# A change to a kernel

A Trainium2 kernel in raw Bass. Each change is traced through the code before it is run; then its result is given, and at the end why.

## The inputs

From the reference program:

~~~python
D_MODEL = 1024
BATCH = 1
SEQ = 512
DEPTH = 1
HEAD_DIM = 64
H_NSA = 4
H_DIL = 6
H_SB = 6
DIL_PAIRS = ((128, 1), (512, 4), (2048, 16))
N_DIL_GROUPS = len(DIL_PAIRS)
H_PER_DIL = H_DIL // N_DIL_GROUPS
CMP_LEN = 32
CMP_STRIDE = 16
CMP_HIDDEN = 128
SEL_BLOCK = 64
SEL_TOPK = 16
WIN_NSA = 512
Q_BLOCK = 128
D_FF = 4 * D_MODEL
N_SOFTMAX_HEADS = H_NSA + H_DIL
RMS_EPS = 1e-6
NEG_INF = -1e30
FORCE_BONUS = 1e4
NSA_Q_W = H_NSA * HEAD_DIM
NSA_KV_W = 6 * HEAD_DIM
NSA_GATE_W = 3 * H_NSA
DIL_W = 3 * H_DIL * HEAD_DIM
SB_W = 3 * H_SB * HEAD_DIM
D_PROJ = NSA_Q_W + NSA_KV_W + NSA_GATE_W + DIL_W + SB_W
PROJ_SPLITS = (NSA_Q_W, NSA_Q_W + NSA_KV_W, NSA_Q_W + NSA_KV_W + NSA_GATE_W,
               NSA_Q_W + NSA_KV_W + NSA_GATE_W + DIL_W)
D_CAT = (H_NSA + H_PER_DIL + H_SB) * HEAD_DIM
DEPTH_2 = 2
CHUNK = 64
N_MIXERS = 2
RWKV_HEAD = 64
RWKV_HEADS = D_MODEL // RWKV_HEAD
DECAY_LORA = 64
AAA_LORA = 64
MV_LORA = 32
GATE_LORA = 160
GN_EPS = 64e-5
CONV_WIDTH = 31
def setup_inputs(seed=0):
    out = dict(first_inputs(seed))
    for name, value in second_inputs(seed + 1).items():
        if name != "x":
            out[name + "_2"] = value
    return out
def setup_inputs(seed=0):
    import zlib
    import numpy as np
    out = dict(_drawn_inputs(seed))
    spreads = {}
    factors = {'norm_mix': 3.493,
     'qk_gain_nsa': 8.0,
     'qk_gain_dil': 8.0,
     'cmp_pe': 2.995,
     'mem_norm_g_2': 8.0,
     'norm_xattn_g_2': 8.0,
     'rwkv_w1_2': 3.434,
     'rwkv_w2_2': 3.43,
     'rwkv_ln_g_2': 3.316,
     'rwkv_ln_b_2': 8.0,
     'conv_b_in_2': 7.59,
     'conv_dw_b_2': 4.285,
     'conv_ln_g_2': 2.875,
     'conv_ln_b_2': 8.0,
     'conv_b_out_2': 5.16}
    for name, (base, spread) in spreads.items():
        noise = np.random.default_rng([zlib.crc32(name.encode()), seed]).standard_normal(out[name].shape)
        drawn = base * np.exp(spread * noise) if base else spread * noise
        out[name] = jnp.asarray(drawn.astype(out[name].dtype))
    for name, factor in factors.items():
        out[name] = (out[name] * factor).astype(out[name].dtype)
    return out
~~~

## The kernel

This version passes the check below. Parts that the changes do not touch are left out, as marked.

~~~python
from contextlib import ExitStack
import numpy as np
import concourse.bass as bass
from concourse import mybir
F32 = mybir.dt.float32
F32R = mybir.dt.float32r
ACT = mybir.ActivationFunctionType
ALU = mybir.AluOpType
AX = mybir.AxisListType
P = 128
T = 512
D = 1024
KD = D // P
HD = 64
NB = T // P
MEM = 256
RING = 4
# ... lines 18 to 21 left out
NEG = -1e30
T_Q, T_CMP, T_KSEL, T_KWIN, T_V, T_DQ, T_DK, T_DV, T_SQ, T_SK, T_SV = 0, 2, 3, 4, 5, 6, 9, 12, 15, 18, 21
N_PROJ = 24
V_TILES = [T_V, T_DV, T_DV + 1, T_DV + 2, T_SV, T_SV + 1, T_SV + 2]
START = 0
F1 = 4096
# ... lines 28 to 34 stand in the diff
             ("cb_in", 16), ("cdw", 8 * TAPS), ("cdw_b", 8), ("cln_g", 8), ("cln_b", 8), ("cb_out", 8),
             ("fdw0", 44 * 3), ("fdw1", 44 * 3), ("gains", 6)]
VEC = {}
_at = 0
for _n, _s in VEC_SIZES:
    VEC[_n] = _at
    _at += _s
N_VEC = _at
HEAD_TILES = 10
WIDE = P
CONST_SIZES = [("ident", 128), ("blockones", 128), ("negtri", 128), ("m4", 512), ("cum", 130), ("eye", 64), ("own", 2 * HEAD_TILES - 2 + WIDE),
# ... lines 46 to 57 left out
        self.sem = nc.alloc_semaphore(name)
# ... lines 59 to 63 left out
        self.sem, self.base = signal.sem, signal.base
    def __call__(self, n):
        return self.base + n
class Arena:
    def __init__(self, k, start):
        self.k, self.at = k, start
    def tile(self, name, *shape, dtype=F32):
        self.k.tiles += 1
        t = self.k.nc.alloc_sbuf_tensor_at(f"{name}_{self.k.tiles}", [P, *shape], dtype, offset=self.at)
        self.at += 4 * int(np.prod(shape))
        return t
    def split(self, name, *shape):
        return Halves(self.tile(f"{name}_hi", *shape, dtype=F32R), self.tile(f"{name}_lo", *shape, dtype=F32R))
# ... lines 77 to 83 left out
    def tile(self, name, shape, dtype):
        self.tiles += 1
        return self.nc.sbuf_tensor(f"{name}_{self.tiles}", shape, dtype)
# ... lines 87 to 92 left out
    def marks(self, *names):
        self.sig(*names)
        out = [Mark(self.signals[n]) for n in names]
        return out if len(out) > 1 else out[0]
    def advance(self, count, *names):
        for n in names:
            self.signals[n].base += count
# ... lines 100 to 115 left out
        self.hi = stack.enter_context(k.tile(f"{name}_hi", [P, *shape], F32R))
        self.lo = stack.enter_context(k.tile(f"{name}_lo", [P, *shape], F32R))
class Halves:
    def __init__(self, hi, lo):
        self.hi, self.lo = hi, lo
def as_float(t):
    return t.bitcast(F32)
class Start:
# ... lines 124 to 131 left out
        self.vecs, self.consts, self.made = k.marks("vecs_landed", "consts_landed", "made")
        self.marks = k.marks("squared", "squares_added", "ahead_hi", "ahead_lo")
        self.free, self.used, self.hi, self.lo = k.sig("bank_free", "chunk_used", "weights_hi", "weights_lo")
        self.hi, self.lo = k.marks("weights_hi", "weights_lo")
# ... lines 136 to 142 left out
    def sync(self, sp):
        k = self.k
        for m in range(KD):
            sp.dma_start(k.x[:, m, :], self.a["x"][:, m, :]).then_inc(self.landed[m].sem, 16)
            if m % 2:
                n = m // 2
                sp.dma_start(k.raw[:, n, :], k.wall[k.first + n]).then_inc(self.slots[n].sem, 16)
    def tensor(self, pe):
        pe.wait_ge(self.made.sem, self.made(2 + len(self.EPS)))
    def scalar(self, act):
        k = self.k
        sq, ac, hi, lo = self.marks
        act.dma_start(k.vecs[:, :], self.a["vecs"]).then_inc(self.vecs.sem, 16)
        act.dma_start(k.consts[:, :], self.a["consts"][:, 0:N_KEEP]).then_inc(self.consts.sem, 16)
        act.wait_ge(self.vecs.sem, self.vecs(16))
        for m in range(KD):
            act.wait_ge(self.landed[m].sem, self.landed[m](16))
            act.activation(self.hs.hi[:, m, :], k.x[:, m, :], ACT.Copy, scale=k.vec("norm_mix", m)).then_inc(hi.sem, 1)
# ... lines 161 to 163 left out
            if m in (1, 3):
                n = m // 2
                act.wait_ge(self.slots[n].sem, self.slots[n](16))
                act.activation(k.w.hi[:, n, :], k.raw[:, n, :], ACT.Copy).then_inc(self.hi.sem, 1)
        act.wait_ge(self.consts.sem, self.consts(16))
        act.wait_ge(self.made.sem, self.made(2 + len(self.EPS)))
    def vector(self, v):
        k = self.k
        sq, ac, hi, lo = self.marks
# ... lines 173 to 178 left out
        v.wait_ge(self.vecs.sem, self.vecs(16))
        def rest(m):
            v.wait_ge(hi.sem, hi(m + 1))
            v.scalar_tensor_tensor(self.hs.lo[:, m, :], k.x[:, m, :], k.vec("norm_mix", m), as_float(self.hs.hi[:, m, :]),
                                   ALU.mult, ALU.subtract).then_inc(lo.sem, 1)
# ... lines 184 to 192 left out
        sq, ac, hi, lo = self.marks
# ... lines 194 to 201 left out
def open_ring(k, arena, n_chunks):
    rests = Arena(k, arena.at)
    k.raw, k.w = arena.tile("raw", RING, 1024), Halves(arena.tile("w_hi", RING, 1024, dtype=F32R), None)
    k.w.lo = rests.tile("w_lo", RING, 1024, dtype=F32R)
# ... lines 206 to 226 left out
class Linear:
    def __init__(self, k, m_tiles, kt, src, act=None, vector=None, pool=None, width=T, feed=None, unroll=False,
                 norm=False, bank=0, ready=None, prev=None, fill=None, release=False, middle=None, packed=False, held=0, early=0):
        self.held, self.early = held, early
        self.k, self.kt, self.src, self.act, self.evict, self.pool = k, kt, src, act, vector, pool
        self.width, self.feed, self.norm, self.bank, self.ready, self.unroll = width, feed, norm, bank, ready, unroll
        self.prev, self.fill, self.middle = prev, fill, middle
# ... lines 234 to 237 left out
        self.marks = k.marks("chunk_used", "bank_free", "weights_hi", "weights_lo", "fed")
# ... lines 239 to 247 left out
        self.raw, self.w, self.slots = k.raw, k.w, k.slots()
# ... lines 249 to 251 left out
        self.summed = k.marks("tile_summed")
# ... lines 253 to 258 left out
    def sync(self, sp):
        used, free, hi_r, lo_r, fed = self.marks
        lead = self.lead
        def load(i, j):
# ... lines 263 to 270 left out
            sp.dma_start(self.raw[:, s, :], source).then_inc(self.slots[s].sem, 16)
# ... lines 272 to 277 left out
    def tensor(self, pe):
        k, src, kt, per, width = self.k, self.src, self.kt, self.per, self.width
        used, free, hi_r, lo_r, fed = self.marks
        summed, root, inverse, added = self.norm_marks
# ... lines 282 to 304 left out
        for i in range(self.n_groups) if by_tile else passes(
# ... lines 306 to 320 left out
            for j in range(4):
# ... lines 322 to 339 left out
                if self.norm and first_group and j == 0:
                    pe.wait_ge(added.sem, added(0))
                    pe.matmul(k.ps[:, other, :], k.ones[:, :], k.squares[:, :], start=True, stop=True
                              ).then_inc(summed.sem, 1)
    def through(self, m):
        return self.kt + self.early if self.early and m == 0 else (m + 1) * self.kt
    def packed_tile(self, pe, m, out, first, last):
        kt, src, width, early = self.kt, self.src, self.width, self.early
        used, lo_r = self.marks[0], self.marks[3]
        for q in range(first, last):
# ... lines 350 to 364 left out
            elif q == kt - 1:
                mm.then_inc(self.summed.sem, 1)
    def split_hi(self, e, i, n):
        used, free, hi_r, lo_r, fed = self.marks
# ... lines 369 to 372 left out
        e.activation(self.w.hi[:, s, :], self.raw[:, s, :], ACT.Copy).then_inc(hi_r.sem, 1)
    def split_lo(self, e, i, n):
        used, free, hi_r, lo_r, fed = self.marks
# ... lines 376 to 380 left out
    def wait_summed(self, e, m):
        used, through = self.marks[0], self.through(m)
        if through % 8 == 0:
            e.wait_ge(used.sem, used(through // 8))
        else:
            e.wait_ge(self.summed.sem, self.summed(sum(1 for t in range(m + 1) if self.through(t) % 8)))
# ... lines 387 to 398 left out
    def scalar(self, e):
        k, per = self.k, self.per
        used, free, hi_r, lo_r, fed = self.marks
        summed, root, inverse, added = self.norm_marks
# ... lines 403 to 409 left out
        if self.norm:
            self.split_step(0, 0, step)
            self.split_step(0, 1, step)
            e.wait_ge(summed.sem, summed(1))
# ... lines 414 to 427 left out
        used, free, hi_r, lo_r, fed = self.marks
# ... lines 429 to 445 left out
    def vector(self, e):
        k = self.k
        summed, root, inverse, added = self.norm_marks
# ... lines 449 to 458 left out
def run(k, *stages):
    with k.nc.Block() as block:
        @block.sync
        def _(sp):
# ... lines 463 to 465 left out
        def _(pe):
# ... lines 467 to 469 left out
        def _(act):
# ... lines 471 to 473 left out
        def _(g):
# ... lines 475 to 477 left out
        def _(v):
# ... lines 479 to 486 left out
def copy_out(k, out, scale=1.0, width=T):
    used, free = k.marks("chunk_used", "bank_free")
    def act(e, i, j):
        e.wait_ge(used.sem, used(i * 4 + (j + 1)))
        e.activation(dyn(out, i * 4 + j)[:, 0:width], k.ps[:, j, 0:width], ACT.Copy, scale=scale).then_inc(free.sem, 1)
    return act
class ClosingTile:
# ... lines 494 to 521 left out
    def sums(self, pe, h):
        product, added, squared, summed, root, inverse, spread = self.closing
# ... lines 524 to 527 left out
        mm.then_inc(summed.sem, 1)
    def spreads(self, pe, h):
        k, (product, added, squared, summed, root, inverse, spread) = self.k, self.closing
# ... lines 531 to 534 left out
    def tile(self, pe):
        k, last = self.k, self.last
        pe.wait_ge(last.evicted.sem, last.evicted(KD - 4 + RING))
        self.side(pe, 0, {})
        pe.wait_ge(last.added.sem, last.added(KD - 1))
        for b in range(4):
            pe.matmul(k.ps[:, 4 + b, 0:1], k.squares[:, b * P:(b + 1) * P], k.ones[:, 0:1], start=True, stop=False)
        pe.wait_ge(last.evicted.sem, last.evicted(KD - 1 + RING))
        self.side(pe, 1, {4: lambda pe: self.sums(pe, 0), 8: lambda pe: self.spreads(pe, 0)})
        self.sums(pe, 1)
        self.spreads(pe, 1)
    def squares(self, act):
        k, (product, added, squared, summed, root, inverse, spread) = self.k, self.closing
        act.wait_ge(self.last.added.sem, self.last.added(KD - 2))
        for h in range(2):
            act.wait_ge(added.sem, added(h + 1))
            act.activation(self.last.squared[:, 1, self.SIDES[h]], k.x[:, KD - 1, self.SIDES[h]], ACT.Square).then_inc(squared.sem, 1)
            act.wait_ge(summed.sem, summed(h + 1))
# ... lines 553 to 576 left out
def residual(k, kt, src, tmp, per=1, bias=None, squares=True, gain=None, feed=None, early=None, bank=0, ready=None, prev=None,
             packed=False, fill=None, closing=False, interleaved=0):
    used, free, sq, ac = k.marks("chunk_used", "bank_free", "squared", "squares_added")
    hi_r, lo_r = k.marks("ahead_hi", "ahead_lo")
    sqt, ahead = tmp.squared, k.ahead
    def rest(e, m):
        e.wait_ge(hi_r.sem, hi_r(m + 1))
        e.scalar_tensor_tensor(ahead.lo[:, m, :], k.x[:, m, :], k.vec(gain, m), as_float(ahead.hi[:, m, :]), ALU.mult,
                               ALU.subtract).then_inc(lo_r.sem, 1)
# ... lines 586 to 604 left out
    def act(e, i, j):
# ... lines 606 to 616 left out
        e.activation(ahead.hi[:, m, :], k.x[:, m, :], ACT.Copy, scale=k.vec(gain, m)).then_inc(hi_r.sem, 1)
# ... lines 618 to 638 left out
class Heads:
# ... lines 640 to 646 left out
    def __init__(self, k, a, pj, start, kc, vc, top, pr_at):
# ... lines 648 to 661 left out
        self.raw = start.sq[:, :, :].rearrange("p a t -> p (a t)")[:, 0:32 * N_CMP].rearrange("p (j n) -> p j n", n=N_CMP)
# ... lines 663 to 667 left out
        self.rt, self.stacked = roots.tile("hn_rt", T), roots.tile("hn_hi", T, dtype=F32R)
# ... lines 669 to 693 left out
        at = self.pr[:, self.TILES[n][0], :].rearrange("p (b t) -> p b t", b=NB)
# ... lines 695 to 699 left out
        for half in range(2):
# ... lines 701 to 777 left out
    def keys(self, v):
# ... lines 779 to 809 left out
    def turn(self, pe, i):
# ... lines 811 to 819 left out
    def turned(self, act, i):
# ... lines 821 to 823 left out
class Projection:
# ... lines 825 to 830 left out
    def __init__(self, k, a, st, pr, vt, gates, cat, hs, pieces):
# ... lines 832 to 834 left out
        self.sp, self.at, self.gw, self.valid = tile("sb_sp", 1280), tile("sb_at", 1280), tile("gates_w", KD, 12), \
            tile("valid", 1)
        self.parts, self.negs = Split(st, k, "sb_parts", 1280), st.enter_context(k.tile("negs", [P, 2, P], F32R))
        self.used, self.free, self.inverse = k.marks("chunk_used", "bank_free", "inverse")
# ... lines 839 to 848 left out
    def linear(self, hs, ready):
        return Linear(self.k, N_PROJ, KD, hs, act=self.in_scalar, vector=self.in_vector, pool=self.in_pool,
                      fill=self.in_tensor, unroll=True, norm=True, ready=ready, middle=self.amid)
# ... lines 852 to 857 left out
    def in_tensor(self, pe, t):
# ... lines 859 to 863 left out
        h, part = self.step(t)
# ... lines 865 to 899 left out
        h, part = self.step(t)
# ... lines 901 to 925 left out
        h, part = self.step(t)
# ... lines 927 to 963 left out
        h, part = self.step(4 * i + j)
# ... lines 965 to 979 left out
    def turn(self, pe, i):
# ... lines 981 to 984 left out
    def turned(self, act, i):
# ... lines 986 to 1031 left out
        for n, part in enumerate((self.parts.hi, self.parts.lo)):
# ... lines 1033 to 1110 left out
class Softmax:
    NM, L, W, E, NMM, EL = range(6)
# ... lines 1113 to 1124 left out
        free = Arena(k, start.hs_at)
# ... lines 1126 to 1131 left out
        self.part = Linear(k, KD, 3, Halves(pj.cat.hi[:, 3:6, :], pj.cat.lo[:, 3:6, :]), packed=True, unroll=True)
# ... lines 1133 to 1147 left out
    def at(self, qb, u):
        if qb:
            return self.k.ps[:, (qb * self.U + u) % 4, 0:self.width(u, qb)]
        bank, c = (1, 2, 0, 3, 1, 2)[u // 8 * 2 + u % 2], u % 8 // 2 * P
        return self.k.ps[:, bank, c:c + self.width(u, qb)]
    def sync(self, sp):
        self.part.sync(sp)
    def tensor(self, pe):
        k, pr, vt, kc, vc, units = self.k, self.pr, self.vt, self.kc, self.vc, self.units
        U, part, probs, width, between, pt = self.U, self.part, self.probs, self.width, self.between, self.pt
        added, projected = self.part.marks[1], self.pj.free
        sc, bi, scaled, scaled_v, tr = k.sig("scores", "biased", "scaled_by_pool", "scaled_by_vector", "transposed")
# ... lines 1160 to 1164 left out
        def scores(qb, u):
            g = qb * U + u
            qt, half, key = units[u][:3]
# ... lines 1168 to 1180 left out
            keys = kc[o:o + 64, 0:w_] if key is None else pr[o:o + 64, key, 0:w_]
            pe.matmul(self.at(qb, u), pr[o:o + 64, qt, qb * P:(qb + 1) * P], keys,
                      start=True, stop=True).then_inc(sc.sem, 1)
        def turn(qb, u):
# ... lines 1185 to 1243 left out
        U, part, probs, stats, width, between = self.U, self.part, self.probs, self.stats, self.width, self.between
        added, NM = self.part.marks[1], self.NM
        sc, bi, ex, wt, scaled = k.sig("scores", "biased", "exps", "weights", "scaled_by_pool")
        scaled_v, tr, oh, oe, sm = k.sig("scaled_by_vector", "transposed", "mixer_out_hi", "mixer_out", "small_steps")
# ... lines 1248 to 1312 left out
    def scalar(self, act):
        k, cat, units, U, part, probs = self.k, self.cat, self.units, self.U, self.part, self.probs
        stats, width, pt, NM, L, E = self.stats, self.width, self.pt, self.NM, self.L, self.E
        NMM = self.NMM
        bi, ex, tr, pt_r, pv = k.sig("biased", "exps", "transposed", "transposed_out", "pv_done")
# ... lines 1318 to 1323 left out
        def merged(qb):
            act.wait_ge(sm.sem, sm(5 * qb + 1))
            for j in range(2):
                act.activation(stats(qb, E)[:, j:6:2], stats(qb, NM)[:, 12 + j:18:2], ACT.Exp,
                               scale=-1.0, bias=stats(qb, NMM)[:, j:j + 1]).then_inc(mg.sem, 1)
# ... lines 1329 to 1360 left out
    def gpsimd(self, gp):
        k, U, part, probs, stats, W = self.k, self.U, self.part, self.probs, self.stats, self.W
# ... lines 1363 to 1381 left out
def first_block(k, a):
    nc = k.nc
    with ExitStack() as outer:
# ... lines 1385 to 1410 left out
        room = Arena(k, low + 128 * 1024)
        tmp = Scratch(room.tile("sqr", 2, T))
        with nc.Block() as block:
            @block.vector
            def _(v):
# ... lines 1416 to 1424 left out
def mlp(k, room, hid, tmp, ready, early):
    half = F1 // P // 2
# ... lines 1427 to 1429 left out
        used, free, whole_r, hi, lo = k.marks("chunk_used", "bank_free", "hidden_whole", "hidden_hi", "hidden_lo")
        def act(e, i, j, free=free, hi=hi):
# ... lines 1432 to 1445 left out
        stages.append(Linear(k, half, KD, k.ahead, act=act, vector=vector, norm=(n == 0), bank=4, prev=KD,
                             ready=ready if n == 0 else None))
# ... lines 1448 to 1450 left out
        stages.append(residual(k, half, hid, tmp, per=2, squares=(n == 1), ready=made, prev=half, early=early if n else None))
    return stages
class Feed:
    def __init__(self, rec, i, whole, before=None):
        self.k, self.rec, self.i, self.whole, self.before = rec.k, rec, i, whole, before
        self.n = whole.shape[1]
        self.marks = rec.k.marks("mix_based", "mix_made", "fed_hi", "fed")
# ... lines 1458 to 1460 left out
        based, made, hi, fed = self.marks
# ... lines 1462 to 1467 left out
        based, made, hi, fed = self.marks
# ... lines 1469 to 1473 left out
        based, made, hi, fed = self.marks
# ... lines 1475 to 1479 left out
        based, made, hi, fed = self.marks
# ... lines 1481 to 1483 left out
class MixInputs:
# ... lines 1485 to 1488 left out
        self.marks = k.marks("summed", "root", "inverse", "squares_added")
# ... lines 1490 to 1494 left out
    def tensor(self, pe):
        k, rec = self.k, self.rec
        summed, root, inverse, added = self.marks
# ... lines 1498 to 1509 left out
    def scalar(self, act):
        k, rec = self.k, self.rec
        summed, root, inverse, added = self.marks
# ... lines 1513 to 1539 left out
    def vector(self, v):
        k, rec = self.k, self.rec
        summed, root, inverse, added = self.marks
# ... lines 1543 to 1579 left out
class Recurrence:
    C = 8
    L = 64
    ORDER = (0, 4, 1, 5, 2, 6, 3, 7)
    def __init__(self, k, a, low):
        self.k, self.a = k, a
        at = lambda kb: Arena(k, low + 1024 * kb)
# ... lines 1587 to 1597 left out
        self.inner_a, self.rt = Arena(k, k.root_at).tile("inner_a", T, dtype=F32R), Arena(k, k.root_at).tile("kk_rt", T)
# ... lines 1599 to 1604 left out
        s.at = rates.at
# ... lines 1606 to 1618 left out
        self.W, self.Q, self.S = late.tile("W", NB, 2, 64), late.tile("Q", NB, 2, 64), late.tile("S", self.C, 64)
        self.turned = (self.q1, self.q2), (late.tile("blocks4", 32, 32), late.tile("blocks5", 32, 32))
# ... lines 1621 to 1637 left out
    def half(self, hh):
# ... lines 1639 to 1648 left out
    def build(self):
        k = self.k
        used, self.free = k.marks("chunk_used", "bank_free")
# ... lines 1652 to 1654 left out
        keys = Linear(k, KD, KD, self.xs, act=self.keys_scalar, vector=self.keys_vector, ready=self.feed_k.handed,
                      fill=self.keys_tensor, release=True, unroll=True)
# ... lines 1657 to 1662 left out
        values = Linear(k, KD, KD, self.xs, act=self.values_scalar, vector=self.values_vector, middle=self.values_middle, ready=self.feed_v.handed,
                        fill=self.values_tensor, unroll=True)
# ... lines 1665 to 1689 left out
    def keys_tensor(self, pe, t):
        k, wait, done = self.k, self.wait, self.done
# ... lines 1692 to 1711 left out
    def keys_scalar(self, act, i, j):
        k, wait, done = self.k, self.wait, self.done
# ... lines 1714 to 1719 left out
        act.activation(self.sq[:, t % 2, :], k.ps[:, j, :], ACT.Square, scale=k.vec("k_k", t)).then_inc(self.k_free.sem, 1)
# ... lines 1721 to 1779 left out
        k, wait, done = self.k, self.wait, self.done
# ... lines 1781 to 1788 left out
        k, wait, done = self.k, self.wait, self.done
# ... lines 1790 to 1802 left out
        wait, done = self.wait, self.done
# ... lines 1804 to 1807 left out
        wait, done = self.wait, self.done
# ... lines 1809 to 1829 left out
        k, wait, done = self.k, self.wait, self.done
# ... lines 1831 to 1843 left out
        wait, done = self.wait, self.done
# ... lines 1845 to 1865 left out
    def values_tensor(self, pe, t):
# ... lines 1867 to 1873 left out
        k, wait = self.k, self.wait
# ... lines 1875 to 1887 left out
        at = slice(8 * (p % 4), 8 * (p % 4) + 8)
# ... lines 1889 to 1898 left out
        k, wait, done = self.k, self.wait, self.done
# ... lines 1900 to 1915 left out
    def solve_steps(self, v, batch):
        wait, done = self.wait, self.done
# ... lines 1918 to 1941 left out
        turned, straight = self.turned[batch]
# ... lines 1943 to 1945 left out
    def place(self, g, p):
        wait, done = self.wait, self.done
# ... lines 1948 to 1952 left out
        turned, straight = self.turned[p // 4]
        at = slice(8 * (p % 4), 8 * (p % 4) + 8)
# ... lines 1955 to 1961 left out
        k, wait, done = self.k, self.wait, self.done
# ... lines 1963 to 2301 left out
class GroupNorm:
# ... lines 2303 to 2326 left out
    def sync(self, sp):
# ... lines 2328 to 2331 left out
        for n in range(2):
            sp.dma_start(k.raw[:, n, :], k.wall[k.first + n]).then_inc(self.slots[n].sem, 16)
        sp.dma_start(self.wb[:, :, :], a["lora_b"][:, 2:4, :]).then_inc(ld.sem, 16)
        for n in range(2, k.lead):
            if n >= RING:
                sp.wait_ge(lo_r.sem, lo_r(n - RING + 1))
            sp.dma_start(k.raw[:, n % RING, :], k.wall[k.first + n]).then_inc(self.slots[n % RING].sem, 16)
# ... lines 2339 to 2349 left out
    def tensor(self, pe):
        k, y = self.k, self.y
        me, ce, sq, va, rt, iv, sp_r, go, n1, n2, nd, zh, zl = self.marks
        squared, summed, root, inverse, normed, hi, fed = self.memory
# ... lines 2354 to 2368 left out
        pe.matmul(k.ps[:, 4, 0:MEM], k.ones[:, :], self.sqm[:, 0, :], start=True, stop=True).then_inc(summed.sem, 1)
    def fill(self, pe, t):
# ... lines 2371 to 2379 left out
    def scalar(self, act):
        k, y = self.k, self.y
        me, ce, sq, va, rt, iv, sp_r, go, n1, n2, nd, zh, zl = self.marks
        squared, summed, root, inverse, normed, hi, fed = self.memory
# ... lines 2384 to 2391 left out
        def split(n):
            act.wait_ge(self.slots[n].sem, self.slots[n].base + 16)
            act.activation(k.w.hi[:, n, :], k.raw[:, n, :], ACT.Copy).then_inc(hi_r.sem, 1)
# ... lines 2395 to 2404 left out
        act.wait_ge(summed.sem, summed(1))
        act.activation(k.root[:, 0:MEM], k.ps[:, 4, 0:MEM], ACT.Sqrt, scale=1.0 / D, bias=k.bias[1e-6]).then_inc(root.sem, 1)
        act.wait_ge(va.sem, va(KD))
        act.activation(self.rtt[:, :], k.ps[:, 2, :], ACT.Sqrt, scale=1.0 / 64, bias=k.bias[64e-5]).then_inc(rt.sem, 1)
# ... lines 2409 to 2420 left out
    def gpsimd(self, g):
# ... lines 2422 to 2428 left out
        for n in range(AHEAD):
            g.wait_ge(hi_r.sem, hi_r(n + 1))
            g.tensor_tensor(k.w.lo[:, n, :], k.raw[:, n, :], as_float(k.w.hi[:, n, :]), ALU.subtract).then_inc(lo_r.sem, 1)
# ... lines 2432 to 2434 left out
        g.tensor_tensor(self.gw_lo[:, :], self.wb[:, 0, :], as_float(self.gw_hi[:, :]), ALU.subtract).then_inc(low.sem, 1)
    def vector(self, v):
        k, y = self.k, self.y
        whole, low, rounded, remainder = self.gains
        me, ce, sq, va, rt, iv, sp_r, go, n1, n2, nd, zh, zl = self.marks
        squared, summed, root, inverse, normed, hi, fed = self.memory
# ... lines 2441 to 2457 left out
        v.wait_ge(rt.sem, rt(1))
# ... lines 2459 to 2461 left out
        v.tensor_tensor(self.gw_rest[64:96, :], self.wb[64:96, 1, :], as_float(self.gw_rest[64:96, :]), ALU.subtract
                        ).then_inc(low.sem, 1)
        v.wait_ge(rounded.sem, rounded(1))
        v.tensor_tensor(self.rows[64:P, :], self.rtt[64:P, :], as_float(self.rows[64:P, :]), ALU.subtract).then_inc(remainder.sem, 1)
# ... lines 2466 to 2473 left out
        def rest(m):
            v.wait_ge(zh.sem, zh(m + 1))
            v.tensor_tensor(self.z.lo[:, m, :], y[:, m, :], as_float(self.z.hi[:, m, :]), ALU.subtract).then_inc(zl.sem, 1)
# ... lines 2477 to 2485 left out
class MemoryKeys:
    def __init__(self, k, km, vt, turned):
        self.k, self.km, self.vt, self.raw = k, km, vt, turned
        self.used, self.free, self.tr, self.te = k.marks("chunk_used", "bank_free", "transposed", "transposed_out")
        k.advance(4, "transposed", "transposed_out")
    def taken(self, act, bank, m):
        act.wait_ge(self.used.sem, self.used(m + 1))
# ... lines 2493 to 2506 stand in the diff
        for n in range(4):
            act.wait_ge(self.tr.sem, self.tr(n + 1))
            act.activation(self.vt[:, n % 2, (n // 2) * 512:(n // 2) * 512 + 512], self.k.ps[:, 4 + n, :], ACT.Copy
                           ).then_inc(self.te.sem, 1)
class Attention:
    U = 16
    def __init__(self, k, km, vt, at):
# ... lines 2514 to 2516 left out
        self.out = Halves(at(0).tile("os_hi", KD, T, dtype=F32R), at(64).tile("os_lo", KD, T, dtype=F32R))
# ... lines 2518 to 2522 left out
    def queries(self, ready):
# ... lines 2524 to 2533 left out
        return Linear(k, KD, KD, k.ahead, vector=vector, act=act, fill=self.tensor_step, norm=True, bank=4, unroll=True,
# ... lines 2535 to 2543 left out
    def tensor_step(self, pe, t):
        k = self.k
        sc, mx, ex, rc, wt, tr, te, po, oh, oe = self.marks
# ... lines 2547 to 2557 left out
        if n is not None:
# ... lines 2559 to 2565 left out
            mm.then_inc(tr.sem, 1)
# ... lines 2567 to 2578 left out
    def vector_step(self, v, t):
        k, st = self.k, self.st
        sc, mx, ex, rc, wt, tr, te, po, oh, oe = self.marks
# ... lines 2582 to 2590 left out
        if n is not None:
            v.wait_ge(oh.sem, oh(n + 1))
            v.tensor_tensor(self.out.lo[:, n, :], k.ps[:, self.out_bank(n), :], as_float(self.out.hi[:, n, :]), ALU.subtract
                            ).then_inc(oe.sem, 1)
    def scalar_step(self, act, t):
        k, st = self.k, self.st
        sc, mx, ex, rc, wt, tr, te, po, oh, oe = self.marks
        for u in self.units(t):
            act.wait_ge(mx.sem, mx(u + 1))
            if u >= 4:
                act.wait_ge(tr.sem, tr(u // 2 - 1))
# ... lines 2602 to 2604 left out
        if n is not None:
            h, qb = n // 2, 2 * (n % 2)
            act.wait_ge(tr.sem, tr(n + 1))
# ... lines 2608 to 2621 left out
            self.tensor_step(pe, t)
    def vector(self, v):
        for t in range(KD, 13):
            self.vector_step(v, t)
    def scalar(self, act):
        for t in range(KD, 13):
# ... lines 2628 to 2644 stand in the diff
        self.linear = Linear(k, 2 * KD, KD, k.ahead, act=self.inputs_scalar, vector=self.inputs_vector, pool=self.inputs_pool,
# ... lines 2646 to 2652 stand in the diff
    def memory(self, keys, ms):
        self.keys = keys
        return Linear(self.k, 2 * KD, KD, ms, act=self.memory_scalar, vector=self.memory_vector, fill=self.memory_tensor,
                      width=MEM, bank=4, prev=0, unroll=True)
# ... lines 2657 to 2668 stand in the diff
            return
        f = 2 * i + j // 2
        v.wait_ge(self.scaled.sem, self.scaled(2 * f + 1))
        v.wait_ge(self.sig_r.sem, self.sig_r(f + 1))
        v.scalar_tensor_tensor(u[:, f, TAPS - 1:], k.ps[:, 4 + j - 1, :], k.vec("cb_in", f), sg[:, f % 2, :],
                               ALU.add, ALU.mult).then_inc(self.free.sem, 2)
        self.taps_vector(v, self.BOUNDS[f], self.BOUNDS[f + 1])
    def taps_vector(self, v, first, last):
        k = self.k
        for pair, n in (divmod(at, self.PAIR_OPS) for at in range(first, last)):
            base = pair * self.PAIR_OPS
            m, t = 2 * pair + n % 2, PE_TAPS + n // 2
            bank = k.ps[:, m % 4, :]
            if n < 2:
                v.wait_ge(self.summed.sem, self.summed(m + 1))
            else:
                v.wait_ge(self.added.sem, self.added(base + n - 1))
            v.scalar_tensor_tensor(bank, self.u[:, m, t:t + T], self.tap(m, t), bank, ALU.mult, ALU.add
# ... lines 2687 to 2707 stand in the diff
        act.wait_ge(self.scaled.sem, self.scaled(2 * f + 2))
        if f >= 2:
# ... lines 2710 to 2721 stand in the diff
            act.activation(self.y[:, m, :], self.k.ps[:, m % 4, :], ACT.Identity, bias=self.k.vec("cdw_b", m)
                           ).then_inc(self.kept.sem, 1)
    def mean_tensor(self, pe, m):
        pe.wait_ge(self.kept.sem, self.kept(max(m, 4) + 1))
        mm = pe.matmul(self.k.ps[:, 0, :], self.k.ones[:, :], self.y[:, m, :], start=(m == 0), stop=(m == KD - 1))
# ... lines 2727 to 2729 left out
        sq = self.norm[2]
        pe.wait_ge(sq.sem, sq(m + 1))
        mm = pe.matmul(self.k.ps[:, 1, :], self.k.ones[:, :], self.sq[:, m, :], start=(m == 0), stop=(m == KD - 1))
        if m == KD - 1:
            mm.then_inc(self.norm[3].sem, 1)
# ... lines 2735 to 2744 stand in the diff
        k, y = self.k, self.y
        me, ce, sq, va, rt, iv, n1, n2, hi, fed = self.norm
        self.taps_vector(v, self.BOUNDS[KD], 4 * self.PAIR_OPS)
        v.wait_ge(me.sem, me(1))
        for m in range(KD):
            v.scalar_tensor_tensor(y[:, m, :], k.ps[:, 0, :], -1.0 / D, y[:, m, :], ALU.mult, ALU.add).then_inc(ce.sem, 1)
        v.wait_ge(rt.sem, rt(1))
        v.reciprocal(k.ps[:, 2, :], self.rt[:, :]).then_inc(iv.sem, 1)
        v.wait_ge(iv.sem, iv(1))
        def rest(m):
            v.wait_ge(hi.sem, hi(m + 1))
            v.tensor_tensor(self.out.lo[:, m, :], y[:, m, :], as_float(self.out.hi[:, m, :]), ALU.subtract
# ... lines 2757 to 2764 left out
    def memory_scalar(self, act, i, j):
        k, y, m = self.k, self.y, 4 * i + j
        me, ce, sq, va, rt, iv, n1, n2, hi, fed = self.norm
        self.keys.taken(act, 4, m)
# ... lines 2769 to 2774 left out
        if m == 14:
            act.wait_ge(va.sem, va(1))
            act.activation(self.rt[:, :], k.ps[:, 1, :], ACT.Sqrt, scale=1.0 / D, bias=k.bias[1e-5]).then_inc(rt.sem, 1)
# ... lines 2778 to 2783 left out
def conv_ffn(k, layer, at, tmp, ready, gain=None, closing=False):
    w0 = VEC[f"fdw{layer}"]
    a_ = Halves(at(64).tile("ffn_a_hi", FFN_PARTS[0], T, dtype=F32R), at(0).tile("ffn_a_lo", FFN_PARTS[0], T, dtype=F32R))
    room = at(88)
    sg, tm, ub = room.tile("ffn_s", 2, T), room.tile("ffn_t", 2, T), at(48).tile("ffn_u", 4, T + 2)
    padz = k.marks("zeroed")
# ... lines 2790 to 2792 left out
    for part, FT in enumerate(FFN_PARTS):
# ... lines 2794 to 2802 left out
        def vector(e, i, j, used=used, free=free, ub_r=ub_r, cv=cv, silu=silu, hi=hi, lo=lo, before=before):
# ... lines 2804 to 2811 left out
            for t in (2, 1, 0):
                for jj in range(2):
# ... lines 2814 to 2820 left out
                    else:
                        if before == 0 and m < 2 and t == 1:
                            e.wait_ge(padz.sem, padz(1))
# ... lines 2824 to 2829 left out
            e.tensor_tensor(a_.lo[:, f, :], tm[:, f % 2, :], as_float(a_.hi[:, f, :]), ALU.subtract).then_inc(lo.sem, 1)
        def pool(e, i, j, used=used):
            if i == 0 and j == 0:
                e.wait_ge(used.sem, used(1))
                e.memset(ub[:, :, 0:2], 0.0).then_inc(padz.sem, 1)
# ... lines 2835 to 2881 left out
def second_block(k, a, recurrence, result):
    nc = k.nc
    low, top = k.low, nc.sbuf_usable_end // 64 * 64 - 4 * 2 * KD * T
    at = lambda kb: Arena(k, low + 1024 * kb)
    assert low + 144 * 1024 <= top
    ring = at(96)
    k.raw, k.w = ring.tile("raw", RING, 1024), ring.split("w", RING, 1024)
    k.lead, k.first, k.limit = RING + AHEAD, k.chunk, k.n_chunks
    room = Arena(k, low + 151 * 1024)
    k.ahead = Arena(k, top).split("ahead", KD, T)
# ... lines 2892 to 2894 left out
    turned = Arena(k, top + 24 * 1024).tile("kv_turned", KD, MEM)
    z = Halves(at(0).tile("z_hi", KD, T, dtype=F32R), at(80).tile("z_lo", KD, T, dtype=F32R))
    gn = GroupNorm(k, a, recurrence, z, at(24).tile("mem", KD, MEM), at(16).tile("sqm", KD, MEM), ms, room, at(56))
    assert room.at <= top + 24 * 1024
    keys = MemoryKeys(k, km, vt, turned)
    def keys_scalar(act, i, j):
        m = 4 * i + j
        keys.taken(act, 0, m)
        if 2 <= m <= KD + 1:
            gn.rounded(act, m - 2)
    kv = Linear(k, 2 * KD, KD, ms, act=keys_scalar, width=MEM, ready=gn.fed, fill=gn.fill, unroll=True)
    out = residual(k, KD, z, tmp, gain="xattn0", ready=gn.handed, prev=0, fill=keys.turn, early=keys.turned)
    stages = [gn, kv, out]
    for layer in range(2):
# ... lines 2909 to 2911 left out
        ffn = conv_ffn(k, layer, at, tmp, os_.handed, gain="mix1" if layer == 0 else None,
                       closing=(layer == 1))
        stages += [q, attention, os_, *ffn]
        if layer:
            break
        conformer = Conformer(k, at, top, ffn[-1].handed, KD)
# ... lines 2918 to 2924 stand in the diff
def build(nc, a, out):
    k = Core(nc)
    k.wall = a["wall"]
    k.n_chunks = a["wall"].shape[0]
    k.x = nc.alloc_sbuf_tensor("x_stream", [P, KD, T], F32)
# ... lines 2930 to 2932 left out
    k.root = nc.alloc_sbuf_tensor("root", [P, T], F32)
    assert k.root_at == k.squares_at + 4 * T and nc.sbuf_base == k.root_at + 4 * T
    k.vecs = nc.alloc_sbuf_tensor("vecs", [P, N_VEC], F32)
# ... lines 2936 to 2940 left out
    k.ident = k.cst("ident", 128)
# ... lines 2942 to 2944 left out
    with ExitStack() as ring:
        ring.enter_context(k.tile("fence", [P, 2 * RING * 1024 + 16], F32))
        open_ring(k, Arena(k, k.low), N_PROJ + 6 + 64 + 3 * KD)
# ... lines 2948 to 2950 left out
def chunks(w):
    K, M = w.shape
    per = -(-K // 1024)
    full = np.zeros((per * 1024, M), w.dtype)
    full[:K] = w
    return np.ascontiguousarray(full.reshape(per, 8, P, M // P, P).transpose(3, 0, 2, 1, 4)).reshape(-1, P, 1024)
def stream(w, early=0):
    K, M = w.shape
    tiles = w.reshape(K // P, P, M // P, P).transpose(2, 0, 1, 3)
    if early:
        first = np.concatenate([tiles[0, :early], tiles[1, :early], tiles[0, early:], tiles[1, early:]])
# ... lines 2962 to 2967 left out
def layout(i):
# ... lines 2969 to 2988 left out
    vecs = {"norm_mix": col(n["norm_mix"][0]), "norm_mlp": col(n["norm_mlp"][0]), "mem_norm": col(n["mem_norm_g_2"]),
# ... lines 2990 to 3018 left out
def constants():
# ... lines 3020 to 3037 left out
    m, half = np.arange(2 * HEAD_TILES)[None] // 2, np.arange(2 * HEAD_TILES)[None] % 2
# ... lines 3039 to 3061 left out
~~~

## The check

Each version is built for the chip and then run in the instruction-level simulator with its race detector on. The run must end, and the outputs must be finite and agree with the reference within bounds. A version can fail by a data race, a semaphore race, a deadlock, NaN or inf, wrong values, a read of memory that it has not written, or a refusal by the build. The simulator fills memory that was never written with NaN and refuses most reads of bytes that still belong to an earlier tile.

## Change 1, to the kernel above

~~~diff
--- before.py
+++ after.py
@@ -28,7 +28,7 @@
 F2 = 2816
 FFN_PARTS = (12, 10)
 TAPS = 31
-PE_TAPS = 7
+PE_TAPS = 9
 VEC_SIZES = [("norm_mix", 8), ("norm_mlp", 8), ("mem_norm", 8), ("mix0", 8), ("mix1", 8),
              ("xattn0", 8), ("xattn1", 8), ("ffn0", 8), ("ffn1", 8), ("final", 8), ("mu", 48),
              ("w0", 8), ("a0", 8), ("k_k", 8), ("k_a", 8), ("r_k", 8), ("ln_g", 8), ("ln_b", 8),
@@ -2493,14 +2493,18 @@
         out = self.km[:, m, :] if m < KD else self.raw[:, m - KD, :]
         act.activation(out, self.k.ps[:, bank + m % 4, 0:MEM], ACT.Copy).then_inc(self.free.sem, 1)
     def turn(self, pe, t):
+        if t == 0:
+            self.turns(pe)
+        self.kept(pe, t)
+    def turns(self, pe):
         k = self.k
-        if t == 0:
-            pe.wait_ge(self.free.sem, self.free(2 * KD + RING))
-            for n in range(4):
-                mb, half = n % 2, n // 2
-                for q in range(4):
-                    mm = pe.transpose(k.ps[:, 4 + n, q * P:(q + 1) * P], self.raw[:, 4 * half + q, mb * P:(mb + 1) * P], k.ident)
-                mm.then_inc(self.tr.sem, 1)
+        pe.wait_ge(self.free.sem, self.free(2 * KD + RING))
+        for n in range(4):
+            mb, half = n % 2, n // 2
+            for q in range(4):
+                mm = pe.transpose(k.ps[:, 4 + n, q * P:(q + 1) * P], self.raw[:, 4 * half + q, mb * P:(mb + 1) * P], k.ident)
+            mm.then_inc(self.tr.sem, 1)
+    def kept(self, pe, t):
         if t == KD - 1:
             pe.wait_ge(self.te.sem, self.te(4))
     def turned(self, act):
@@ -2628,17 +2632,25 @@
             self.scalar_step(act, t)
 class Conformer:
     PAIR_OPS = 2 * (TAPS - PE_TAPS)
-    BOUNDS = (0, 0, 12, 34, 48, 70, 96, 118, 140)
+    BOUNDS = (0, 0, 11, 31, 44, 64, 88, 108, 128)
     def __init__(self, k, at, top, ready, prev):
         self.k = k
         room = at(17)
         self.u, self.sg = at(0).tile("conv_u", KD, T + TAPS - 1), room.tile("conv_s", 2, T)
-        self.rt, self.y, self.diag = room.tile("ln_rt", T), at(64).tile("conv_y", KD, T), at(80).tile("conv_dg", 4, PE_TAPS, P)
+        self.rt, self.y = room.tile("ln_rt", T), at(64).tile("conv_y", KD, T)
+        self.taps_hi, self.taps_lo = room.tile("taps_hi", KD, PE_TAPS, dtype=F32R), room.tile("taps_lo", KD, PE_TAPS)
+        diagonals, window, early_keys = at(80), at(56), Arena(k, at(56).at - 4 * PE_TAPS * P)
+        self.diag_hi = [diagonals.tile("conv_dg_hi", PE_TAPS, P, dtype=F32R) for _ in range(2)]
+        self.diag_lo = [a.tile("conv_dg_lo", PE_TAPS, P, dtype=F32R) for a in (diagonals, early_keys)]
+        self.W = T + PE_TAPS - 1
+        self.u_hi = [window.tile("conv_u_hi", self.W, dtype=F32R) for _ in range(2)]
+        self.u_lo = [a.tile("conv_u_lo", self.W, dtype=F32R) for a in (window, at(28))]
         self.sq = Arena(k, top).tile("ln_sq", KD, T)
         self.out = Halves(at(0).tile("ys_hi", KD, T, dtype=F32R), at(80).tile("ys_lo", KD, T, dtype=F32R))
         self.used, self.free, self.sig_r, self.scaled = k.marks("chunk_used", "bank_free", "sigmoid_made", "normed_sums")
         self.dg, self.padz, self.summed, self.added, self.kept = k.marks("diagonals", "zeroed", "taps_summed", "taps_added",
                                                                          "conv_taken")
+        self.parts, self.u_hi_r, self.u_lo_r = k.marks("tap_parts", "conv_u_hi", "conv_u_lo")
         self.norm = k.marks("gn_mean", "gn_centred", "gn_squared", "gn_var", "gn_root", "gn_inverse", "gn_scaled",
                             "gn_shifted", "fed_hi", "fed")
         self.handed = self.norm[9]
@@ -2646,7 +2658,9 @@
                              fill=self.inputs_tensor, unroll=True, norm=True, bank=4, ready=ready, prev=prev)
         k.advance(KD, "sigmoid_made", "taps_summed", "conv_taken")
         k.advance(2 * KD, "normed_sums")
-        k.advance(KD * PE_TAPS, "diagonals")
+        k.advance(2 * KD * PE_TAPS, "diagonals")
+        k.advance(2, "tap_parts")
+        k.advance(KD, "conv_u_hi", "conv_u_lo")
         k.advance(1, "zeroed", "gn_mean", "gn_var", "gn_root", "gn_inverse")
         k.advance(KD * (TAPS - PE_TAPS), "taps_added")
         k.advance(KD, "gn_centred", "gn_squared", "gn_scaled", "gn_shifted", "fed_hi", "fed")
@@ -2657,12 +2671,26 @@
     def tap(self, m, t):
         c = VEC["cdw"] + TAPS * m + t
         return self.k.vecs[:, c:c + 1]
+    def taps(self):
+        c = VEC["cdw"]
+        return self.k.vecs[:, c:c + KD * TAPS].rearrange("p (m t) -> p m t", t=TAPS)[:, :, 0:PE_TAPS]
     def inputs_pool(self, g, i, j):
         if i == 0 and j == 0:
             g.wait_ge(self.used.sem, self.used(1))
             g.memset(self.u[:, :, 0:TAPS - 1], 0.0).then_inc(self.padz.sem, 1)
+        if j % 2:
+            f = 2 * i + j // 2
+            g.wait_ge(self.u_hi_r.sem, self.u_hi_r(f + 1))
+            if f >= 2:
+                g.wait_ge(self.summed.sem, self.summed(f - 1))
+            g.tensor_tensor(self.u_lo[f % 2][:, :], self.u[:, f, 0:self.W], as_float(self.u_hi[f % 2][:, :]), ALU.subtract
+                            ).then_inc(self.u_lo_r.sem, 1)
     def inputs_vector(self, v, i, j):
         k, u, sg = self.k, self.u, self.sg
+        if i == 0 and j == 0:
+            v.wait_ge(self.parts.sem, self.parts(1))
+            v.tensor_tensor(self.taps_lo[:, :, :], self.taps(), as_float(self.taps_hi[:, :, :]), ALU.subtract
+                            ).then_inc(self.parts.sem, 1)
         v.wait_ge(self.used.sem, self.used(4 * i + j + 1))
         v.tensor_tensor(k.ps[:, 4 + j, :], k.ps[:, 4 + j, :], k.root[:, :], ALU.mult).then_inc(self.scaled.sem, 1)
         if j % 2 == 0:
@@ -2687,21 +2715,25 @@
                                    ).then_inc(self.added.sem, 1)
     def taps_tensor(self, pe, m):
         k = self.k
-        if m == 0:
-            pe.wait_ge(self.padz.sem, self.padz(1))
-        pe.wait_ge(self.free.sem, self.free(2 * m + 2 + RING))
-        pe.wait_ge(self.dg.sem, self.dg(PE_TAPS * (m + 1)))
+        pe.wait_ge(self.u_hi_r.sem, self.u_hi_r(m + 1))
+        pe.wait_ge(self.u_lo_r.sem, self.u_lo_r(m + 1))
+        pe.wait_ge(self.dg.sem, self.dg(2 * PE_TAPS * (m + 1)))
         if m >= 4:
             pe.wait_ge(self.kept.sem, self.kept(m - 3))
+        hi, lo, u_hi, u_lo = self.diag_hi[m % 2], self.diag_lo[m % 2], self.u_hi[m % 2], self.u_lo[m % 2]
         for t in range(PE_TAPS):
-            mm = pe.matmul(k.ps[:, m % 4, :], self.diag[:, m % 4, t, :], self.u[:, m, t:t + T], start=(t == 0),
-                           stop=(t == PE_TAPS - 1))
+            pe.matmul(k.ps[:, m % 4, :], hi[:, t, :], u_hi[:, t:t + T], start=(t == 0), stop=False)
+            pe.matmul(k.ps[:, m % 4, :], hi[:, t, :], u_lo[:, t:t + T], start=False, stop=False)
+            mm = pe.matmul(k.ps[:, m % 4, :], lo[:, t, :], u_hi[:, t:t + T], start=False, stop=(t == PE_TAPS - 1))
         mm.then_inc(self.summed.sem, 1)
     def inputs_tensor(self, pe, t):
         for m in {3: (0,), 4: (1,), 6: (2,), 8: (3,), 10: (4,), 12: (5,), 14: (6,)}.get(t, ()):
             self.taps_tensor(pe, m)
     def inputs_scalar(self, act, i, j):
         k = self.k
+        if i == 0 and j == 0:
+            act.activation(self.taps_hi[:, :, :], self.taps(), ACT.Copy).then_inc(self.parts.sem, 1)
+            self.diagonal(act, 0)
         if j % 2 == 0:
             return
         f = 2 * i + j // 2
@@ -2710,12 +2742,24 @@
             act.wait_ge(self.free.sem, self.free(2 * (f - 1) + RING))
         act.activation(self.sg[:, f % 2, :], k.ps[:, 4 + j, :], ACT.Sigmoid, bias=k.vec("cb_in", 8 + f)
                        ).then_inc(self.sig_r.sem, 1)
-        if f >= 4:
-            act.wait_ge(self.summed.sem, self.summed(f - 3))
-        for t in range(PE_TAPS):
-            act.activation(self.diag[:, f % 4, t, :], k.ident, ACT.Copy, scale=self.tap(f, t)).then_inc(self.dg.sem, 1)
+        if f == 0:
+            act.wait_ge(self.padz.sem, self.padz(1))
+        act.wait_ge(self.free.sem, self.free(2 * f + 2 + RING))
+        if f >= 2:
+            act.wait_ge(self.summed.sem, self.summed(f - 1))
+        act.activation(self.u_hi[f % 2][:, :], self.u[:, f, 0:self.W], ACT.Copy).then_inc(self.u_hi_r.sem, 1)
         if f in (4, 6):
             self.keep(act, f // 2 - 2)
+        if f + 1 < KD:
+            self.diagonal(act, f + 1)
+    def diagonal(self, act, m):
+        if m == 0:
+            act.wait_ge(self.parts.sem, self.parts(2))
+        if m >= 2:
+            act.wait_ge(self.summed.sem, self.summed(m - 1))
+        for out, part in ((self.diag_hi[m % 2], as_float(self.taps_hi)), (self.diag_lo[m % 2], self.taps_lo)):
+            for t in range(PE_TAPS):
+                act.activation(out[:, t, :], self.k.ident, ACT.Copy, scale=part[:, m, t:t + 1]).then_inc(self.dg.sem, 1)
     def keep(self, act, pair):
         act.wait_ge(self.added.sem, self.added(self.PAIR_OPS * (pair + 1)))
         for m in (2 * pair, 2 * pair + 1):
@@ -2735,10 +2779,12 @@
     def memory_tensor(self, pe, t):
         if t == 0:
             self.taps_tensor(pe, KD - 1)
-        for m in {6: (0, 1, 2), 7: (3, 4, 5), 11: (6, 7)}.get(t, ()):
+        for m in {6: (0, 1, 2), 7: (3, 4, 5), 12: (6, 7)}.get(t, ()):
             self.mean_tensor(pe, m)
-        for m in {13: (0, 1, 2, 3), 14: (4, 5, 6, 7)}.get(t, ()):
+        for m in {14: range(KD)}.get(t, ()):
             self.variance_tensor(pe, m)
+        if t == 2 * KD - 1:
+            self.keys.turns(pe)
     def memory_vector(self, v, i, j):
         if i or j:
             return
@@ -2918,7 +2964,7 @@
         again = MemoryKeys(k, km, vt, turned)
         kv = conformer.memory(again, ms)
         out = residual(k, KD, conformer.out, tmp, bias="cb_out", gain="xattn1", ready=conformer.handed, prev=2 * KD,
-                       fill=again.turn, early=again.turned)
+                       fill=again.kept, early=again.turned)
         stages += [conformer.linear, kv, out]
     run(k, *stages, FinalNorm(k, ffn[-1], result))
     close_ring(k)
~~~

### Trace

1. The hunks in order.
- `PE_TAPS` goes 7 to 9, so `PAIR_OPS` goes 48 to 44.
- `MemoryKeys.turn` is split into `turns` (transposes into banks 4..7) and `kept` (the `te` wait).
- `BOUNDS` is rewritten. The four fp32 diagonals become `diag_hi` and `diag_lo` pairs. New tiles are `taps_hi`, `taps_lo`, `u_hi`, `u_lo`.
- New semaphores are `tap_parts`, `conv_u_hi`, `conv_u_lo`. "diagonals" advances by 144.
- `inputs_pool` makes `u_lo`, `inputs_vector` makes `taps_lo`, and `taps_tensor` runs three F32R products per tap.
- `inputs_scalar` makes `taps_hi`, `u_hi` and the diagonals one tile ahead.
- `memory_tensor` moves the mean of 6 and 7 to t=12, all variances to t=14, and `turns` to t=15. The residual's fill becomes `again.kept`.

2. Constants. There are 31-9 = 22 vector taps, and a pair has 44 ops, so four pairs make 176. `k.advance(KD * (TAPS - PE_TAPS), "taps_added")` gives 8*22 = 176. Diagonals: 18 per tile times 8 is 144, equal to `2 * KD * PE_TAPS`. `tap_parts` gets 2, one from each of two engines in sequence, and `u_hi_r` and `u_lo_r` get 8 each. `BOUNDS` ends at 128 and `taps_vector(v, self.BOUNDS[KD], 4 * self.PAIR_OPS)` does 128..176. All counts agree.

3. Bytes from `low`. `conv_u` is 8*542*4 = 17344, below 17408. `room` at 17 KiB holds `sg` 4096 and `rt` 2048, reaching 23 KiB; both tap tiles add 288 each, ending at 24128. `diagonals` holds three tiles of 4608, giving 80..93.5 KiB, under the ring at 96. `diag_lo[1]` is 51.5..56 KiB. `window` holds three tiles of 2080 from 56 KiB, ending near 62.1, under `y` at 64. `u_lo[1]` is 28..30.03 KiB. None overlaps another conformer tile that is printed.

4. Do the new places hold live data of others? `ffn_u` is 48..56.03 KiB and the ffn halves are 0..24 and 64..88. The conformer's first writes there follow `used(1)` of its linear or `summed(1)` of its norm, which TensorE raises after the ffn residual's matmuls; the Trainium skill's TensorE page says matmuls complete in program order. So those readers are finished. The addresses of `km`, `vt` and `ms` are in omitted lines. The name `early_keys` suggests that `diag_lo[1]` lies over `km`. If `km` is 48..56 KiB, its block 3 is the first one touched, and it is written after `used` of memory tile 3. Tap tile 7 was issued in the t=0 fill, ahead of tile 3, so that case is ordered. For `ms` at 28 KiB the printed lines give no evidence of an overlap.

5. First trip of the parts. ScalarE at (0,0) writes `taps_hi` and increments `parts` to 1. VectorE waits `parts(1)` and increments to 2. ScalarE in `diagonal(act, 0)` waits `parts(2)`. VectorE needs only the root, which the norm lines place ahead of the tile loop as far as they are printed. There is no cycle, and no rival increment can meet either wait.

6. Tile 1 (f=0). VectorE scales, ScalarE makes the sigmoid, and VectorE writes `u[:,0,30:]` with `free` +2. ScalarE waits `padz(1)` and `free(2+RING)`, then writes `u_hi[0]` from `u[:,0,0:520]`. The pool waits `u_hi_r(1)` and writes `u_lo[0]`. ScalarE goes on to `diagonal(act, 1)`. TensorE fill 3 needs `u_hi_r(1)`, `u_lo_r(1)` and `dg(18)`; all exist after tile 1.

7. Tile 3 (f=1). ScalarE waits `free(4+RING)`, then `diagonal(act, 2)` waits `summed(1)`, which comes from fill 3. VectorE in ops 0..11 needs `summed(2)`, from fill 4. Fill 4 needs `u_hi_r(2)`, `u_lo_r(2)` and `dg(36)`. VectorE's `free` increment stands before its `taps_vector` call, so ScalarE proceeds and the loop is open.

8. Middle trip, f=4 (tile 9). `u_hi[0]` waits `summed(3)`, from fill 6. `keep(act, 0)` waits `added(44)`, reached at f=3 because `BOUNDS[4]` is 44. `diagonal(act, 5)` waits `summed(4)`, from fill 8. Fill 10 needs `kept(1)`, produced just before. At f=6, `keep(act, 1)` waits `added(88)`, equal to `BOUNDS[6]`, done at f=5. Fill 12 needs `kept(2)` and fill 14 needs `kept(3)`; both hold.

9. Last trip, f=7 (tile 15). `u_hi[1]` and `u_lo[1]` wait `summed(6)`, from fill 12. Memory fill 0 runs tap tile 7 with `kept(4)`, `dg(144)`, `u_hi_r(8)` and `u_lo_r(8)`, all present. VectorE in 128..176 needs `summed(7)` from fill 14 and `summed(8)` from memory fill 0, and neither waits on it.

10. Can the pool's new wait starve weight splitting? At tile 2f+1 it waits for `u_hi_r(f+1)`, which needs that tile's `used` and `summed(f-1)`, from no later than fill 2f-2 (fill 3 for f=2). Nothing later is needed, so it drains.

11. Overwrites. `u_hi[f % 2]` is read by TensorE and by the pool. `summed(f-1)` covers TensorE, and tap tile f-2 had itself waited `u_lo_r(f-1)`, which covers the pool. The diagonals wait `summed(m-1)`, meaning tap tile m-2 is complete. Closed by these waits.

12. Operands. Both matmul sides are F32R, written by ScalarE or the pool as F32R. A start at element t is 4-byte aligned. The pool touches SBUF only. `scale=part[:, m, t:t + 1]` is a `[P,1]` fp32 view. `as_float(self.taps_hi)` bitcasts a whole tile, while the printed uses elsewhere bitcast slices; whether the handle accepts that is not shown. hi*hi, hi*lo and lo*hi keep near-fp32 values, with `start` only on the first of 27 matmuls.

13. Mean and variance. The mean at t=6 waits `kept(5)`, freeing bank 0, and at t=12 `kept(8)`. The variance in bank 1 follows at t=14. ScalarE's wait on `va(1)` stands at m=14 after `taken`, so fill 14 can be reached whether it precedes or follows the tile's matmuls. The lines making the squares are omitted.

14. `turns` at t=15 waits `free(2 * KD + RING)`, all sixteen evictions, tile 15 included. If fill runs before tile 15's matmuls this hangs; if after, ScalarE evicts on `used(16)` and the wait is met. The call site is left out. Banks 4..7 are then idle, `raw` is complete, and `again.turned` later reads on `tr`. `kept` still waits `te(4)` before the next bank-4 stage. `raw` shares bytes with `ahead.lo`, rewritten only in the residual stage, after these transposes in TensorE order.

15. Weighing. No printed line shows a fault. The open points are the fill position for `turns`, the bitcast of a handle, and the unseen occupants of 28 and 56 KiB. The riskiest new access is the overwrite of `u_hi` and `u_lo`, closed by `act.wait_ge(self.summed.sem, self.summed(f - 1))` and its twin on the pool. The version is expected to pass, with a hang at `turns` as the next likeliest end.

Verdict before the run: it passes the check (chance of passing: 75 in 100).

### Result

The version passed the check. It also gave the right result on a Trainium2 chip.

## Why change 1 passed

A near version failed with a data race:

~~~text
PsumBankConflict: PSUM bank conflict (core 0): Activation READ(ps) and the earlier PE WRITE(ps) both use PSUM bank 4, partitions 0-31, and nothing orders them: the earlier instruction is PE instruction #5925 and engine Activation is only synchronized with PE instructions through #5922.
Prior Instruction I-12283 :  PE Matmult out=[dt.float32@ps_set+2432:[[4096, 128], [1, 128]]] in=[dt.float32@consts_set:[[1238, 128], [1, 128]], dt.float32@kv_turned_109_10873_set+768:[[2048, 128], [1, 128]]] start_tensor_calc=True stop_tensor_calc=True is_transpose=True tile_size=(128, 128) tile_position=(0, 0)  update:S[transposed]++1
[cut]
~~~

From that version to this one:

~~~diff
--- before.py
+++ after.py
@@ -2504,5 +2504,5 @@
             for q in range(4):
                 mm = pe.transpose(k.ps[:, 4 + n, q * P:(q + 1) * P], self.raw[:, 4 * half + q, mb * P:(mb + 1) * P], k.ident)
-                mm.then_inc(self.tr.sem, 1)
+            mm.then_inc(self.tr.sem, 1)
     def kept(self, pe, t):
         if t == KD - 1:
~~~

The run's pass depends on what `transposed` counts. In `turns`, each n sends four transposes into bank 4+n, and `mm.then_inc(self.tr.sem, 1)` stands outside the `q` loop. Only the q=3 transpose increments, and by the Trainium skill's TensorE page matmuls complete in program order. So `act.wait_ge(self.tr.sem, self.tr(n + 1))` is met only once bank 4+n is whole, and four increments match `k.advance(4, "transposed", "transposed_out")`.

The near version had that line inside the loop. The first transpose then met `tr(1)`, and ScalarE could copy bank 4 while the rest were still being written. The message fits: ScalarE is ordered only through PE #5922, and the conflicting write is #5925, three later. Its output offset 2432 is 2048+384 (bank 4, q=3), and its input offset 768 is block 3 of `kv_turned`. Sixteen increments would also overrun the advance of four.

The deciding rule comes from the code's counts and the message. The skill's PSUM page adds that a TensorE write and a ScalarE read of one bank and quadrant at once raise a collision; the near version's chip behaviour is not run.

The transposes' own start is guarded by `pe.wait_ge(self.free.sem, self.free(2 * KD + RING))`. The last eviction meets it, and the fill order let it finish.

The trace in hindsight. The forecast was right. Two sentences are false, both without effect on the verdict. Step 3 says that no new tile overlaps another printed conformer tile, but the three tiles of `diagonals` (80..93.5 KiB) lie under `ys_lo`, which starts at `at(80)` and takes 16 KiB; the printed write of `self.out.lo` comes after VectorE's wait on the mean, which needs all the tap sums, so the diagonals have been read by then. Step 10 says that nothing later than fill 3 is needed for f=2, but `free(2 * f + 2 + RING)` there also needs VectorE to finish its taps of f=1, which wait `summed(2)` from fill 4; that fill still comes before tile 5. Steps 5 to 11 decided it by running the fill table against `summed`, `kept`, `dg` and `added`; the recount agrees: 176 vector taps, 144 diagonals, and `added` at 44 and 88. Step 14 reached `turns` but only said that `turned` reads on `tr`; it did not check that one increment covers four transposes, which is the near version's fault. Steps 4, 13 and 14 rested on left-out lines: the place of `km` was a guess, and the squares and the fill's call site are not printed. The result settles the fill order at t=15, the whole-tile bitcast in `as_float(self.taps_hi)`, and, for these runs, the tiles at 28 and 56 KiB.

To carry over. When a loop that fills a PSUM bank with several transposes is moved or re-indented, check that the increment stays on the last transpose for that bank, and that the total still equals the consumer's wait values and the `advance` count.
